# A change to a kernel

A Trainium2 kernel in raw Bass. Each change is traced through the code before it is run; then its result is given, and at the end why.

## The inputs

From the reference program:

~~~python
D_MODEL = 1024
BATCH = 1
SEQ = 256
DEPTH = 2
D_MIX = D_MODEL
D_CONV = D_MIX // 4
D_POOL = D_MIX // 4
D_ATTN = D_MIX // 2
N_HEADS = 4
HEAD_DIM = D_ATTN // (2 * N_HEADS)
V_DIM = 2 * HEAD_DIM
CONV_WIDTH = 31
POOL_WINDOWS = (2, 4, 8, 16)
N_POOL_GROUPS = len(POOL_WINDOWS)
POOL_GROUP_DIM = D_POOL // N_POOL_GROUPS
D_FF = 256 * ((8 * D_MODEL // 3 + 255) // 256)
D_IN = 2 * D_CONV + D_POOL + 3 * D_ATTN
Q_BLOCK = 128
NORM_EPS = 1e-6
GRID_W = 64
CTX_LEN = 256
N_EVEN = (DEPTH + 1) // 2
N_ODD = DEPTH // 2
EPS = 1e-6
FOURIER_GROUPS = 4
FOURIER_GROUP_DIM = 128
FOURIER_WIDTH = FOURIER_GROUPS * FOURIER_GROUP_DIM
CONV_GROUPS = 4
CONV_WIDTH_2 = 512
CONV_K = 3
EVEN_IN = FOURIER_WIDTH + 3 * CONV_WIDTH_2
EVEN_OUT = FOURIER_WIDTH + CONV_WIDTH_2
N_HEADS_2 = 16
N_KV_HEADS = 4
GQA_GROUP = N_HEADS_2 // N_KV_HEADS
HEAD_DIM_2 = 64
Q_DIM = N_HEADS_2 * HEAD_DIM_2
KV_DIM = N_KV_HEADS * HEAD_DIM_2
QKV_OUT = Q_DIM + 2 * KV_DIM
WINDOW = 128
ATT_BLOCK = 128
def setup_inputs(seed=0):
    out = dict(first_inputs(seed))
    for name, value in second_inputs(seed + 1).items():
        if name != "x":
            out[name + "_2"] = value
    return out
def setup_inputs(seed=0):
    import zlib
    import numpy as np
    out = dict(_drawn_inputs(seed))
    spreads = {}
    factors = {'ffn1_norm': 2.698,
     'conv_dw_bias': 2.738,
     'conv_ln_gain': 4.008,
     'conv_ln_bias': 4.471,
     'q_norm': 3.2,
     'k_norm': 3.308,
     'attn_subln': 3.243,
     'ffn2_norm': 3.976,
     'ctx_2': 2.675,
     'b_mod_2': 2.793,
     'norm_mix_g_2': 4.798,
     'norm_ffn_g_2': 12.941,
     'q_norm_g_2': 45.084,
     'k_norm_g_2': 51.369,
     'sink_logit_2': 8.0,
     'b_router_g_2': 34.945,
     'b_router_e_2': 50.732}
    for name, (base, spread) in spreads.items():
        noise = np.random.default_rng([zlib.crc32(name.encode()), seed]).standard_normal(out[name].shape)
        drawn = base * np.exp(spread * noise) if base else spread * noise
        out[name] = __import__('jax').numpy.asarray(drawn.astype(out[name].dtype))
    for name, factor in factors.items():
        out[name] = (out[name] * factor).astype(out[name].dtype)
    return out
~~~

## The kernel

This version passes the check below. Parts that the changes do not touch are left out, as marked.

~~~python
from contextlib import ExitStack
import concourse.bass as bass
import numpy as np
from concourse import mybir
ALU = mybir.AluOpType
ACT = mybir.ActivationFunctionType
X = mybir.AxisListType.X
F32 = mybir.dt.float32
F32R = mybir.dt.float32r
U32 = mybir.dt.uint32
I32 = mybir.dt.int32
P = 128
# ... lines 13 to 20 left out
BANK = 512
# ... lines 22 to 33 left out
TAP_STEPS = (CONV_W + 3) // 4
MIX_ORDER = (3, 4, 5, 6, 0, 1, 7, 8, 2)
ZW = SEQ + 4 * (TAP_STEPS - 1)
EXPERTS = 32
# ... lines 38 to 42 left out
BLK = 64
EXTRA = (16, 8)
BLOCKS = tuple(EXPERTS + e for e in EXTRA)
# ... lines 46 to 57 left out
def const_table():
# ... lines 59 to 65 left out
    put("tri", i[:, None] < i[None, :])
    put("iota", np.broadcast_to(i, (P, P)))
    put("tokid", 2 * (i[:, None] + P * (np.arange(8) % 4)[None, :]) + (np.arange(8) // 4)[None, :] - 4096)
    put("halfid", 8192 + (i >= BLK))
# ... lines 70 to 74 left out
    pos = np.stack([t // 64, t % 64], -1).astype(np.float32)
    ang = (pos[:, :, None] * freq).astype(np.float32).astype(np.float64)
# ... lines 77 to 86 left out
    for g, wd in enumerate(POOL_WINDOWS):
# ... lines 88 to 92 left out
def build(nc, A, out):
    G0 = panel_plan()
    _, CA = const_table()
    lam_init = [0.8 - 0.6 * float(np.exp(-0.3 * l)) for l in range(DEPTH)]
    slopes = [float(np.exp2(np.float32(-8.0 * (h + 1) / HEADS))) for h in range(HEADS)]
    mod_dram = nc.dram_tensor("mod_rows", (2, 2 * 6 * D), F32, kind="Internal").ap()
    h_dram = nc.dram_tensor("router_rows", (4 * P, D), F32, kind="Internal").ap()
    y_dram = nc.dram_tensor("expert_rows", (4 * P * 4, BANK), F32, kind="Internal").ap()
    R0, R1, R2, R3 = 0, 4096, 4096 + 3072, 4096 + 3072 + 3456
    with ExitStack() as ctx:
        def sb(name, shape, dt=F32):
            return ctx.enter_context(nc.sbuf_tensor(name, shape, dt))
        def sem(name):
            return ctx.enter_context(nc.semaphore(name))
# ... lines 107 to 117 left out
        K = sb("consts", [P, CA["resident"][1]])
        ones = sb("ones", [P, P])
# ... lines 120 to 138 left out
        rows_table = sb("row_of_slot", [P, BLOCKS[0]], U32)
        rows_col = sb("row_of_slot_col", [P, 2], U32)
        extra_id = sb("extra_expert", [P, EXTRA[0]], I32)
        ps = ctx.enter_context(nc.psum_tensor("ps", [P, 8, BANK], F32))
        psf = ps[:, :, :].rearrange("p b c -> p (b c)")
        def k(name):
            a, n = CA[name]
            return K[:, a:a + n]
        def w(a, n):
            return W[:, a:a + n]
        ident, tri, iota = k("ident"), k("tri"), k("iota")
# ... lines 150 to 152 left out
        post_rows = [w(R0, 2048).rearrange("p (t d) -> p t d", t=2), w(R2, 2048).rearrange("p (t d) -> p t d", t=2)]
        def norm_source(n):
            return {4: post_rows[0], 8: hrow, 9: hrow, 11: hrow}.get(n, xres)
        def square_out(n):
            return w(R1 + 2048, D) if n < 8 else w(R2 + 2048, D)
        def dve_square_out(n):
            return w(R1, D) if n <= 8 else w(R2 + 1024, D)
        def diag(n):
            a = R0 + 3584 if n < 8 else R3 + 2048 if n in (8, 10) else R2 + 1280
# ... lines 162 to 166 left out
        def hT_at(n, kk, s):
            width = 128 * NORMS[n]
            return slice(kk * width + s * 256, kk * width + s * 256 + 256)
# ... lines 170 to 172 left out
        tapw = [w(a, 1024).rearrange("p (q j m) -> p q j m", q=4, j=TAP_STEPS) for a in (R2 + 2048, R3)]
# ... lines 174 to 176 left out
        up = w(R2, 512).rearrange("p (t n) -> p t n", t=2)
        dT = w(R2 + 512, 512).rearrange("p (c n) -> p c n", c=2)
        sqt = w(R2 + 1024, 1024)
        qn = w(R2 + 2048, 1024)
# ... lines 181 to 192 left out
        osq = w(R2 + 1024, 512)
        on = w(R2 + 1536, 512)
# ... lines 195 to 197 left out
        mod_raw = w(R2, MOD_COLS)
        cond = w(R2 + MOD_COLS, KD * 32).rearrange("p (k m) -> p k m", k=KD)
# ... lines 200 to 209 left out
        prod = w(R2, 1024)
# ... lines 211 to 219 left out
        sq2 = w(R2, 2048)
# ... lines 221 to 232 left out
        yg = [w(a, 2048).rearrange("p (c n) -> p c n", c=2) for a in (R0, R0 + 2048, R1, R2)]
        def r(at, *shape):
            v = w(R2 + at, int(np.prod(shape)))
            return v if len(shape) == 1 else v.rearrange(
                {2: "p (a b) -> p a b", 3: "p (a b c) -> p a b c"}[len(shape)],
                **dict(zip("abc", shape)))
# ... lines 239 to 241 left out
        logitT = w(R2 + 2048, 512)
        r_gexp = r(144, 4, GROUPS)
        r_goh = r(160, 4, GROUPS)
        r_gcand = r(176, 4, GROUPS)
        r_gneg = r(192, 4, GROUPS)
        r_em = r(256, 4, EXPERTS)
        r_em2 = r(384, 4, EXPERTS)
# ... lines 249 to 255 stand in the diff
        r_nx = r(1312, EXPERTS)
        r_t1 = r(1344, EXPERTS)
        r_xs = r(1376, EXPERTS)
        r_shift = r(1408, EXPERTS)
# ... lines 260 to 263 left out
        r_sl = r(2544, 2, 4)
        r_sli = r(2552, 2, 4).bitcast(I32)
        r_blki = r(2560, 2, 4).bitcast(I32)
        r_ini = r(2568, 2, 4).bitcast(I32)
        r_blkf = r(2576, 2, 4)
        r_inf = r(2584, 2, 4)
        r_more = r(2592, EXPERTS, 7)
        r_blk = r(2816, 8, 48)
        r_onehot = r(256, 8, BLK)
# ... lines 273 to 280 left out
        w_ready = sem("w_ready")
        panel_done = sem("panel_done")
        x_landed = sem("x_landed")
        const_landed = sem("const_landed")
# ... lines 285 to 291 stand in the diff
        mod_stored = sem("mod_stored")
        gain_landed = sem("gain_landed")
        modb_landed = sem("mod_rows_landed")
        gate_landed = sem("gate_rows_landed")
# ... lines 296 to 303 left out
        hT_hi = sem("hT_hi_ready")
        hT_lo = sem("hT_ready")
        silu_ready = sem("silu_ready")
        act_ready = sem("activated_ready")
# ... lines 308 to 314 stand in the diff
        pool_copied = sem("pool_rows_then_diff_copied")
        pool_ps_ready = sem("pool_diff_then_product_ready")
        ln_sums_ready = sem("mean_then_variance_ready")
        ln_part_ready = sem("centred_square_then_ln_ready")
# ... lines 319 to 357 left out
        router_hi = sem("router_w_hi_ready")
        router_lo = sem("router_w_split")
        logit_ready = sem("logits_ready")
        logitT_copied = sem("logits_transposed_copied")
# ... lines 362 to 368 stand in the diff
        table_ready = sem("table_ready")
        xg_landed = [[sem(f"gathered_{m}_{i}") for i in range(2)] for m in range(DEPTH)]
        xgt_ready = sem("gathered_transposed")
        xT_ready = sem("gatheredT_ready")
# ... lines 373 to 394 left out
        NORMS = [2, 2, 2, 0, 2, 2, 2, 0, 4, 4, 4, 2]
# ... lines 396 to 441 left out
        def _(sp):
            def load(p, j, src, down=False):
# ... lines 444 to 447 left out
                dst, landed_in, _ = raw_slot(j)
                sp.dma_start(dst.rearrange("p (k n) -> p k n", k=2 if down else KD), src).then_inc(landed_in, 16)
            def cols(wt, c0):
                return wt.rearrange("(k p) n -> p k n", p=P)[:, :, bass.ds(c0, PC)]
            def rows(wt, k0):
                return wt.rearrange("(k p) n -> p k n", p=P)[:, bass.ds(k0, 2), :]
            sp.dma_start(xres[:, 0:2, :], A["x"][0].rearrange("(t p) d -> p t d", p=P)).then_inc(x_landed, 16)
            def mod_load(f, kk):
                l, c0 = divmod(f * MOD_COLS, 6 * D)
                sp.wait_ge(mod_free, KD * f + kk + 1)
                sp.dma_start(mod_raw, A["w_mod_2"][l][bass.ds(kk * P, P), c0:c0 + MOD_COLS]).then_inc(mod_landed, 16)
# ... lines 459 to 475 left out
            def panels(name, wt, starts):
                for j, c0 in enumerate(starts):
# ... lines 478 to 484 left out
            def moe(m):
                w1, w3 = (A[n][m].rearrange("e (p k) n -> p e (k n)", k=KD) for n in ("w1_2", "w3_2"))
                w2 = A["w2_2"][m].rearrange("e (p c) n -> p e (c n)", c=4)
                def part(wt, e, h):
                    return wt[:, bass.ds(e, 1), h * 2048:(h + 1) * 2048]
                def expert_load(y, back, x, src):
                    sp.wait_ge(expert_done, MAIN * m + y - back + 1)
                    first_load(x, src)
                def first_load(x, src):
                    sp.dma_start(expert_raw(m, x).rearrange("p (a n) -> p a n", a=1), src).then_inc(expert_landed[x], 16)
                def once_load(i, src):
                    sp.dma_start(once_raw(i).rearrange("p (a n) -> p a n", a=1), src).then_inc(once_landed, 16)
# ... lines 497 to 536 left out
                with sp.If(used > 0):
                    sp.wait_ge(expert_done, MAIN * (m + 1))
                    extra_loads(sp.value_load(extra_id[0:1, 0:1], min_val=0, max_val=EXPERTS - 1))
                    with sp.Fori(1, EXTRA[m]) as i:
                        e = sp.value_load(extra_id[0:1, bass.ds(i, 1)], min_val=0, max_val=EXPERTS - 1)
# ... lines 542 to 554 left out
        def _(pe):
            def product(dst, a, b, start, stop):
                pe.matmul(dst, a[0], b[0], start=start, stop=False)
                pe.matmul(dst, a[0], b[1], start=False, stop=False)
                return pe.matmul(dst, a[1], b[0], start=False, stop=stop)
# ... lines 560 to 573 left out
            def rows_product(p, lhs, nt, out_at):
                pe.wait_ge(w_ready, p + 1)
                wt = hi3(slot(p))
                for t in range(nt):
                    for kk in range(KD):
                        mm = product(out_at(t), lhs(kk, t), at(wt, slice(None), kk, slice(None)), kk == 0, kk == KD - 1)
# ... lines 580 to 638 left out
            def mix1(l):
# ... lines 640 to 643 left out
                def rows_part(b, t, dst, wait_h=False):
# ... lines 645 to 650 left out
                def rows_panel(b, bank, half, wait_h=False):
                    pe.wait_ge(w_ready, p + b + 1)
                    for t in range(2):
                        mm = rows_part(b, t, ps[:, bank + t, half * 256:half * 256 + 256], wait_h and t == 0)
# ... lines 655 to 707 left out
                def taps(c):
                    if c == 0:
                        pe.wait_ge(taps_landed, 32 * (l + 1))
# ... lines 711 to 733 left out
                def out_part(q, t, kks, first=False, last=False):
                    wt = hi3(slot(po + q))
                    for kk in kks:
                        mm = product(ps[:, 2 * q + t, 0:256], T(2048 + kk * 256 + t * P, P),
                                     at(wt, slice(None), kk, slice(None)), first and kk == kks[0], last and kk == kks[-1])
# ... lines 739 to 823 left out
            def even():
# ... lines 825 to 830 left out
                for s in (1, 0):
                    for t in (2 * s, 2 * s + 1):
                        for kk in range(KD):
                            if t % 2 == 0:
                                hT_wait(8, kk, s)
                            mm = product(ps[:, t, 0:256], hT4(kk, t), at(hi3(slot(p)), slice(None), kk, slice(None)),
# ... lines 837 to 839 left out
                def chans(pp, b0):
                    pe.wait_ge(w_ready, pp + 1)
                    for c in range(2):
                        for kk in range(KD):
                            mm = product(ps[:, b0 + c, :], at(hi3(slot(pp)), slice(None), kk, slice(c * P, (c + 1) * P)),
# ... lines 845 to 883 left out
                for t in range(4):
                    for kk in range(KD):
                        mm = product(ps[:, 2 * t + 1, 256:512], hT4(kk, t), at(hi3(slot(last)), slice(None), kk, slice(None)),
                                     kk == 0, kk == KD - 1)
                    mm.then_inc(panel_done if t == 3 else out_tile_done, 1)
            def moe(m):
                nt, n = TILES[m], 9 + 2 * m
                nb, b0 = BLOCKS[m], EXPERTS * m
# ... lines 892 to 895 left out
                for s in streams_of(n):
                    for kk in range(KD):
                        hT_wait(n, kk, s)
                        for part, half in enumerate((t_hi, t_lo)):
                            mm = pe.matmul(ps[0:2 * NLOG, 0, s * 256:s * 256 + 256], router_split(kk), half[:, hT_at(n, kk, s)],
                                           start=kk == 0 and part == 0, stop=kk == KD - 1 and part == 1)
                mm.then_inc(logit_ready, 1)
                pe.wait_ge(logitT_copied, m + 1)
                for t in range(nt):
# ... lines 905 to 922 stand in the diff
                    for kk in range(KD):
                        mm = pe.transpose(ps[:, par, kk * BLK:(kk + 1) * BLK], rows[:, kk, :], ident[0:BLK, 0:BLK])
                    return mm
                def up_half(par, h, w1, w3):
                    for j in range(4):
                        kk = 4 * h + j
                        first = pe.matmul(ps[0:BLK, 2 + par, :], xT[:, par, kk * BLK:(kk + 1) * BLK],
                                          w1[:, j * BANK:(j + 1) * BANK], start=kk == 0, stop=kk == KD - 1)
                        mm = pe.matmul(ps[BLK:P, 2 + par, :], xT[:, par, kk * BLK:(kk + 1) * BLK],
                                       w3[:, j * BANK:(j + 1) * BANK], start=kk == 0, stop=kk == KD - 1)
# ... lines 933 to 938 left out
                def down_half(par, h, w2):
                    for j in range(2):
                        c = 2 * h + j
                        for half in range(2):
                            mm = pe.matmul(ps[BLK * half:BLK * half + BLK, 6 + par, :], am[:, par, c * BLK:(c + 1) * BLK],
                                           w2[:, j * D + half * BANK:j * D + (half + 1) * BANK], start=c == 0, stop=c == 3)
# ... lines 945 to 999 left out
                with pe.If(used > 0):
                    pe.wait_ge(y_copied, b0 + EXPERTS)
                    with pe.Fori(0, EXTRA[m]) as i:
                        pe.wait_ge(ex_gathered[m], 16 * i + 16)
                        rows = xg[0:BLK, 0, :].rearrange("s (p k) -> s k p", k=KD)
                        for kk in range(KD):
                            mm = pe.matmul(ps[:, 0, kk * BLK:(kk + 1) * BLK], rows[:, kk, :], ident[0:BLK, 0:BLK],
# ... lines 1007 to 1023 left out
            def odd():
# ... lines 1025 to 1027 left out
                for t in range(2):
                    for kk in range(KD):
                        if t == 0:
                            hT_wait(10, kk)
                        mm = product(ps[:, 2 * t, 0:256], hT4(kk, t), at(hi3(slot(p)), slice(None), kk, slice(None)),
# ... lines 1033 to 1097 left out
        def _(act):
            def load(dst, src, s):
                act.dma_start(dst, src).then_inc(s, 16)
# ... lines 1101 to 1103 left out
            def split(p, j=None, i12=0):
                j = p if j is None else j
                src, landed_in, count = raw_slot(j)
# ... lines 1107 to 1109 left out
                act.copy(slot(j)[0], src).then_inc(w_hi_ready, 1)
            load(K[:, :], consts("resident"), ident_landed)
            load(gain_cols[:, :, :], A["gain_cols"], cond_landed)
            act.wait_ge(cond_zero, 2)
            load(cond[:, :, 0:2], A["cond_cols"], cond_landed)
            act.wait_ge(ones_ready, 1)
            def square(n, src, a, b, col):
                act.drain()
                return act.activation(square_out(n)[:, a:b], src[:, a:b], ACT.Square, scale=D ** -0.5,
# ... lines 1119 to 1139 left out
            def after_post(n):
# ... lines 1141 to 1150 left out
                square(n, rows[:, 1, :], BANK, D, 3).then_inc(sums_ready, 1)
            def norm(n, mid=None):
# ... lines 1153 to 1158 left out
                elif n in (1, 5):
# ... lines 1160 to 1162 left out
                    square(n, xres[:, 1, :], BANK, D, 1).then_inc(sums_ready, 1)
# ... lines 1164 to 1208 left out
            def mix1(l):
# ... lines 1210 to 1212 left out
                def head_squares(i):
                    act.wait_ge(panel_done, p + 2 * i + 2)
                    act.activation(sqt, psf[:, (4 + 2 * i) * BANK:(6 + 2 * i) * BANK], ACT.Square).then_inc(sq_ready, 1)
# ... lines 1216 to 1270 left out
                act.copy(w(R2, 512), ps[:, 1, :]).then_inc(pool_copied, 1)
# ... lines 1272 to 1275 left out
                act.copy(w(R2 + 512, 512), ps[:, 1, :]).then_inc(pool_copied, 1)
# ... lines 1277 to 1379 left out
            def moe(m):
# ... lines 1381 to 1461 left out
                for t in range(nt):
                    act.dma_start(yg[t].rearrange("p c n -> p (c n)"),
                                  y_dram.rearrange("(r c) n -> r (c n)", c=4)[t * P:(t + 1) * P, :]).then_inc(yg_landed[t], 16)
# ... lines 1465 to 1487 left out
            def odd():
# ... lines 1489 to 1499 left out
                act.activation(sq2, psf[:, 0:4 * BANK], ACT.Square).then_inc(sq_ready, 1)
# ... lines 1501 to 1504 left out
                act.activation(sq2[:, 0:1024], psf[:, 4 * BANK:6 * BANK], ACT.Square).then_inc(sq_ready, 1)
# ... lines 1506 to 1508 left out
                act.copy(w(R3 + 2048, 1024), psf[:, 6 * BANK:8 * BANK]).then_inc(v2_ready, 1)
# ... lines 1510 to 1532 left out
                def attended_hi(b):
                    act.wait_ge(o_ready, 16 + 4 * b + 4)
                    act.copy(t_hi[:, b * BANK:(b + 1) * BANK], ps[:, 4 + b, :]).then_inc(ao_hi, 1)
# ... lines 1536 to 1554 left out
        def _(dve):
# ... lines 1556 to 1583 left out
            dve.memset(early[:, :], 0.0).then_inc(cond_zero, 1)
            dve.memset(cond[:, :, :], 0.0).then_inc(cond_zero, 1)
# ... lines 1586 to 1588 left out
            dve.memset(ones[:, :], 1.0).then_inc(ones_ready, 1)
# ... lines 1590 to 1746 left out
            def head_norm(src, dst, nh, gain_row, scale, count, mid):
                dve.wait_ge(sq_ready, count)
                dve.tensor_reduce(ss[:, 0:nh], sqt.rearrange("p (h n) -> p h n", n=HD), X, ALU.add).then_inc(qks_ready, 1)
# ... lines 1750 to 1757 left out
            def mix1(l):
# ... lines 1759 to 1803 left out
                def centre():
                    dve.wait_ge(ln_sums_ready, 2 * l + 1)
                    dve.tensor_tensor(conv_acc, conv_acc, ps[:, 1, 0:256].unsqueeze(1).to_broadcast([P, 2, 256]), ALU.subtract)
# ... lines 1807 to 1811 left out
                def normalise():
# ... lines 1813 to 1817 left out
                    dve.tensor_tensor(conv_acc, conv_acc, sig[:, 1, :].unsqueeze(1).to_broadcast([P, 2, 256]),
# ... lines 1819 to 1825 left out
                def sub_sums(qt):
                    dve.wait_ge(osq_ready, 2 * l + qt + 1)
                    dve.tensor_reduce(ss[:, 32:36], osq.rearrange("p (h n) -> p h n", h=4), X, ALU.add).then_inc(oss_ready, 1)
                def sub_rows(qt):
# ... lines 1830 to 1837 left out
                    dve.scalar_tensor_tensor(o3, o3, 1.0 - lam_init[l],
                                             r1[:, 384:512].unsqueeze(1).to_broadcast([P, 4, P]),
# ... lines 1840 to 1847 left out
                head_norm(psf[:, 4 * BANK:6 * BANK], qn, 16, r1[:, 0:HD], HD ** -0.5, 2 * l + 1, p + 4)
                split(p + 5)
                dve.drain()
                head_norm(psf[:, 6 * BANK:8 * BANK], kn, 16, r1[:, HD:2 * HD], 1.0, 2 * l + 2, p + 6)
# ... lines 1852 to 1913 left out
            def gated_residual_4(first_panel):
# ... lines 1915 to 1917 left out
                parts = w(R2, 2048).rearrange("p (t n) -> p t n", t=4)
                sums = psf.rearrange("p (t n) -> p t n", t=4)
                a = slice(0, 512)
                pair = lambda v, s: v[:, s, a].unsqueeze(1).to_broadcast([P, 2, 512])
# ... lines 1922 to 1929 left out
                a = slice(512, D)
# ... lines 1931 to 1942 left out
            def gated_residual_2(first_panel):
# ... lines 1944 to 1946 left out
                parts = w(R2, 512).rearrange("p (t n) -> p t n", t=2)
                for q in range(4):
                    a = slice(q * 256, (q + 1) * 256)
                    pair = lambda v: v[:, 0, a].unsqueeze(1).to_broadcast([P, 2, 256])
# ... lines 1951 to 2001 left out
            def first_max(v, nt, width, mx, eq, cand, oh):
                iw = iota[:, 0:width].unsqueeze(1).to_broadcast([P, nt, width])
                dve.tensor_reduce(mx, v, X, ALU.max)
                dve.drain()
                dve.tensor_tensor(eq, v, spread(mx, [P, nt, width]), ALU.is_equal)
                dve.drain()
                dve.scalar_tensor_tensor(cand, eq, -1000.0, iw, ALU.mult, ALU.add)
                dve.drain()
                dve.tensor_reduce(r_s[:, 15, 0:nt], cand, X, ALU.min)
                dve.drain()
                dve.tensor_tensor(oh, cand, spread(r_s[:, 15, 0:nt], [P, nt, width]), ALU.is_equal)
# ... lines 2013 to 2018 stand in the diff
                    a = rest(v[:, :, 1, :], router_w[:, m, 4 * h:4 * h + 4, :], v[:, :, 0, :])
                a.then_inc(router_lo, 1)
                for s in streams_of(n):
                    hT_rest(n, s)
                dve.tensor_tensor(rs[:, 0:nt], rs[:, 0:nt], rt[:, 0:nt], ALU.mult)
                dve.drain()
                def normed_rows(tiles):
                    for t in tiles:
# ... lines 2027 to 2032 stand in the diff
                lp = ps[:, 1, 0:2 * nt * NLOG].rearrange("p (t s n) -> p t s n", t=nt, s=2)
                dve.tensor_tensor(lg, lp[:, :, 1, :], router_b[:, m, :].unsqueeze(1).to_broadcast([P, nt, NLOG]), ALU.add)
                dve.drain()
# ... lines 2036 to 2039 left out
                dve.tensor_tensor(r_gcand[:, 0:nt, :], lg[:, :, 0:GROUPS], spread(S(0), [P, nt, GROUPS]),
                                  ALU.subtract).then_inc(route_max_ready, 1)
# ... lines 2042 to 2044 left out
                oh1, oh2, cand = r_oh1[:, 0:nt, :], r_oh2[:, 0:nt, :], r_cand[:, 0:nt, :]
# ... lines 2046 to 2048 left out
                                      spread(r_gneg[:, t, :], [P, GROUPS, PER_GROUP]), ALU.add)
                dve.drain()
                first_max(em, nt, EXPERTS, S(1), em2, cand, oh1)
                dve.scalar_tensor_tensor(em2, oh1, -3 * BIG, em, ALU.mult, ALU.add)
# ... lines 2053 to 2060 stand in the diff
                dve.tensor_scalar(S(7), S(5), 1.0, None, ALU.add)
                dve.drain()
                dve.tensor_tensor(S(8), S(6), S(7), ALU.mult)
                dve.drain()
# ... lines 2065 to 2134 stand in the diff
                dve.tensor_tensor(ex, ix, bx(excl), ALU.is_ge)
                dve.tensor_tensor(ex2, ix, bx(incl), ALU.is_lt)
                dve.drain()
                dve.tensor_tensor(ex, ex, ex2, ALU.mult)
                dve.drain()
                dve.tensor_tensor(ex, ex, bx(iota[:, 0:32]), ALU.mult)
                dve.drain()
                dve.tensor_reduce(r_exid[:, 0:nx], ex, X, ALU.add)
                dve.drain()
                dve.tensor_copy(extra_id[:, 0:nx], r_exid[:, 0:nx])
                dve.tensor_copy(extra_used[0:1, m:m + 1], incl[0:1, EXPERTS - 1:EXPERTS])
# ... lines 2146 to 2184 left out
                if m == 0:
                    dve.wait_ge(modb_landed, MODB[2])
                    dve.scalar_tensor_tensor(scale_cols[:, :, :], scale_cols[:, :, :], 1.0,
                                             gain_cols[:, 7, :].unsqueeze(1).to_broadcast([P, 2, KD]), ALU.add, ALU.mult)
                    for i, (g, scale) in enumerate(((rows2[:, 0:HD], HD ** -0.5), (rows2[:, HD:2 * HD], 1.0))):
                        gh = g.rearrange("p (a h n) -> p a h n", a=2, h=2)
                        for j, f in enumerate(("cos", "sin")):
                            for t in range(2):
                                turn_t = rope_cs[:, 2 * i + j, t, :].rearrange("p (a h n) -> p a h n", a=2, h=2)
                                angles = k(f)[:, t * 32:(t + 1) * 32].rearrange("p (a n) -> p a n", a=2)
                                for half in range(2):
                                    dve.scalar_tensor_tensor(turn_t[:, :, half, :], angles, scale, gh[:, :, half, :],
# ... lines 2197 to 2224 left out
            def rope(x, turned, cos, sin):
# ... lines 2226 to 2228 left out
                half = lambda v, i: v.rearrange("p h (a i n) -> p h a i n", a=2, i=2)[:, :, :, i, :]
                dve.tensor_tensor(xc, x, cos.unsqueeze(1).to_broadcast(shape), ALU.mult)
                dve.tensor_tensor(xs, x, sin.unsqueeze(1).to_broadcast(shape), ALU.mult)
                dve.drain()
                dve.tensor_tensor(half(turned, 0), half(xc, 0), half(xs, 1), ALU.subtract)
                dve.tensor_tensor(half(turned, 1), half(xc, 1), half(xs, 0), ALU.add)
                dve.drain()
            def odd():
# ... lines 2237 to 2242 left out
                dve.tensor_reduce(ss[:, 0:32], sq2.rearrange("p (h n) -> p h n", n=HD), X, ALU.add).then_inc(qks_ready, 1)
# ... lines 2244 to 2253 left out
                dve.tensor_reduce(ss[:, 0:16], sq2[:, 0:1024].rearrange("p (h n) -> p h n", n=HD), X, ALU.add).then_inc(qks_ready, 1)
# ... lines 2255 to 2257 left out
                dve.tensor_tensor(k3, psf[:, 4 * BANK:6 * BANK].rearrange("p (h n) -> p h n", n=HD),
# ... lines 2259 to 2263 left out
                dve.tensor_tensor(k3[:, 8:16, :], k3[:, 8:16, :], rows2[:, HD:2 * HD].unsqueeze(1).to_broadcast([P, 8, HD]), ALU.mult)
# ... lines 2265 to 2295 left out
                def attended_rest(b):
                    dve.wait_ge(ao_hi, 4 + b + 1)
                    a = slice(b * BANK, (b + 1) * BANK)
# ... lines 2299 to 2310 left out
            moe(0)
            odd()
            moe(1)
        @block.gpsimd
# ... lines 2315 to 2320 stand in the diff
                    pool.tensor_copy(table_col[0:BLK, par:par + 1], table[0:BLK, bass.ds(b, 1)])
                    pool.drain()
                    return pool.indirect_dma_start(out=xg[0:BLK, par, :], out_offset=None, in_=h_dram,
                                                   in_offset=bass.IndirectOffsetOnAxis(ap=table_col[0:BLK, par:par + 1], axis=0),
                                                   bounds_check=nt * P - 1, oob_is_err=False)
                def rows_out(b, par):
                    pool.tensor_copy(rows_col[:, par:par + 1], rows_table[:, bass.ds(b, 1)])
                    pool.drain()
                    return pool.indirect_dma_start(out=y_dram, in_=ysb[:, par, :], in_offset=None,
                                                   out_offset=bass.IndirectOffsetOnAxis(ap=rows_col[:, par:par + 1], axis=0),
                                                   bounds_check=4 * nt * P - 1, oob_is_err=False)
# ... lines 2332 to 2369 left out
            def spread_glu(l):
                pool.wait_ge(glu_ready, 2 * l + 1)
                for sh in range(4):
                    for q in range(4):
                        pool.dma_start(zrep[32 * sh:32 * sh + 32, :, q, :],
                                       zpad[32 * q:32 * q + 32, :, sh:sh + ZW]).then_inc(zrep_landed, 16)
# ... lines 2376 to 2387 left out
            def load(dst, src, s):
                pool.dma_start(dst, src).then_inc(s, 16)
# ... lines 2390 to 2392 left out
            def load_taps(l):
                for c in range(2):
                    pool.wait_ge(qkt_ready, 2 * l + c + 1)
                    load(tapw[c].rearrange("p q j m -> p (q j m)"), A["tap_blocks"][l, c], taps_landed)
            pool.wait_ge(cond_zero, 2)
# ... lines 2398 to 2404 left out
            for half in range(2):
                load(pool_bd[64 * half:64 * half + 64, :, :, 64 * half:64 * half + 64].rearrange("p l c n -> p (l c) n"),
                     A["pool_w"].rearrange("l (c h) i o -> h i (l c) o", h=2)[half], const_landed)
# ... lines 2408 to 2427 left out
def kernel(**inputs):
# ... lines 2429 to 2431 left out
    I = {n: np.asarray(v) for n, v in inputs.items()}
    def cols(v):
        return v.reshape(v.shape[0], -1, P).transpose(0, 2, 1)
    L = DEPTH
    a["cols1"] = np.ascontiguousarray(np.concatenate(
        [cols(I["conv_dw_bias"]), cols(I["conv_ln_gain"]), cols(I["conv_ln_bias"]), cols(I["pool_scale"])],
        axis=2).transpose(1, 0, 2))
    step = np.pad(I["conv_dw"], ((0, 0), (0, 4 * TAP_STEPS - CONV_W), (0, 0))).reshape(L, TAP_STEPS, 4, 2, 4, 32)
    blocks = np.zeros((L, 2, 4, 32, 4, TAP_STEPS, 32), np.float32)
    i = np.arange(32)
    blocks[:, :, :, i, :, :, i] = step.transpose(5, 0, 3, 2, 4, 1)
    a["tap_blocks"] = np.ascontiguousarray(blocks.reshape(L, 2, P, 4 * TAP_STEPS * 32))
    a["rows1"] = np.ascontiguousarray(np.concatenate(
        [I["q_norm"], I["k_norm"], I["lambda_q1"], I["lambda_k1"], I["lambda_q2"], I["lambda_k2"],
         I["attn_subln"]], axis=1).reshape(-1))
# ... lines 2447 to 2450 left out
    a["router_w"] = np.ascontiguousarray(
        np.concatenate([I["w_router_g_2"], I["w_router_e_2"]], axis=2).reshape(L, KD, P, NLOG).transpose(2, 0, 1, 3))
    a["router_b"] = np.ascontiguousarray(
        np.concatenate([I["b_router_g_2"], I["b_router_e_2"]], axis=1).reshape(-1))
# ... lines 2455 to 2468 left out
~~~

## The check

Each version is built for the chip and then run in the instruction-level simulator with its race detector on. The run must end, and the outputs must be finite and agree with the reference within bounds. A version can fail by a data race, a semaphore race, a deadlock, NaN or inf, wrong values, a read of memory that it has not written, or a refusal by the build. The simulator fills memory that was never written with NaN and refuses most reads of bytes that still belong to an earlier tile.

## Change 1, to the kernel above

~~~diff
--- before.py
+++ after.py
@@ -249,7 +249,10 @@
         r_cand = r(512, 4, EXPERTS)
         r_oh1 = r(640, 4, EXPERTS)
         r_oh2 = r(768, 4, EXPERTS)
-        r_mem = r(896, 4, EXPERTS)
+        r_oh = w(R2 + 640, 256).rearrange("p (k t n) -> p k t n", k=2, t=4)
+        r_chosen = w(R2 + 256, 256).rearrange("p (k t n) -> p k t n", k=2, t=4)
+        r_mem = r(3200, 5, EXPERTS)
+        r_before = r(896, 4, EXPERTS)
         r_slot = r(1024, 4, EXPERTS)
         r_tmp = r(1152, 4, EXPERTS)
         r_cnt = r(1280, EXPERTS)
@@ -285,7 +288,7 @@
         cond_landed = sem("cond_landed")
         bmod_landed = sem("bmod_landed")
         ones_ready = sem("ones_ready")
-        cond_zero = sem("cond_cleared")
+        cond_zero = sem("cond_cleared_then_no_row_ids")
         ident_landed = sem("resident_consts_landed")
         cond_ready = sem("cond_ready")
         mod_copied = sem("mod_copied")
@@ -308,7 +311,7 @@
         x_ready = sem("residual_ready")
         act_mix_ready = sem("sigmoid_then_lambda_exp_ready")
         glu_ready = sem("glu_then_lambda_dots_ready")
-        taps_landed = sem("conv_taps_landed")
+        taps_landed = sem("conv_taps_then_empty_scatter_landed")
         zrep_landed = sem("shifted_glu_landed")
         convps_ready = sem("conv_product_ready")
         conv_ready = sem("conv_ready")
@@ -362,7 +365,7 @@
         extra_ready = sem("extra_experts_ready")
         route_max_ready = sem("group_then_top_max_ready")
         route_exp_ready = sem("group_then_top_exp_ready")
-        member_ready = sem("membership_ready")
+        member_ready = sem("membership_then_tiles_before_ready")
         pos_ready = sem("positions_ready")
         onehot_ready = sem("slot_onehots_ready")
         tps_ready = sem("table_product_ready")
@@ -905,18 +908,18 @@
                     mm = pe.transpose(ps[:, 1, 2 * t * NLOG:2 * (t + 1) * NLOG], logitT[0:2 * NLOG, t * P:(t + 1) * P],
                                       ident[0:2 * NLOG, 0:2 * NLOG])
                 mm.then_inc(logit_ready, 1)
-                pe.wait_ge(member_ready, m + 1)
-                for t in range(nt + 1):
-                    for u in range(min(t + 1, nt)):
-                        mm = pe.matmul(ps[:, 1, t * 32:(t + 1) * 32], tri if u == t else ones[:, :], r_mem[:, u, :],
-                                       start=u == 0, stop=u == min(t, nt - 1))
-                mm.then_inc(pos_ready, 1)
+                span = EXPERTS * (nt + 1)
+                pe.wait_ge(member_ready, 2 * m + 1)
+                pe.matmul(ps[:, 1, 0:span], tri, r_mem[:, 0:nt + 1, :].rearrange("p t n -> p (t n)"), start=True, stop=False)
+                pe.wait_ge(member_ready, 2 * m + 2)
+                pe.matmul(ps[:, 1, EXPERTS:span], ones[:, :], r_before[:, 0:nt, :].rearrange("p t n -> p (t n)"),
+                          start=False, stop=True).then_inc(pos_ready, 1)
                 pe.wait_ge(onehot_ready, m + 1)
-                for i in range(2 * nt):
-                    for half in range(2):
-                        mm = pe.matmul(ps[BLK * half:BLK * half + BLK, 2, 0:nb], r_onehot[:, i, :], r_blk[:, i, 0:nb],
+                for half in range(2):
+                    for i in range(2 * nt):
+                        mm = pe.matmul(ps[BLK * half:BLK * half + BLK, 2 + half, 0:nb], r_onehot[:, i, :], r_blk[:, i, 0:nb],
                                        start=i == 0, stop=i == 2 * nt - 1)
-                mm.then_inc(tps_ready, 1)
+                    mm.then_inc(tps_ready, 1)
                 pe.wait_ge(table_ready, m + 1)
                 def turn(par):
                     rows = xg[0:BLK, par, :].rearrange("s (p k) -> s k p", k=KD)
@@ -2013,6 +2016,9 @@
                 dve.drain()
             def moe(m):
                 nt, n, nb, b0, nx = TILES[m], 9 + 2 * m, BLOCKS[m], EXPERTS * m, EXTRA[m]
+                if m == 0:
+                    dve.tensor_copy(rows_col[:, 0:1], k("halfid"))
+                    dve.drain().then_inc(cond_zero, 1)
                 dve.wait_ge(router_hi, m + 1)
                 for h, half in enumerate((t_hi, t_lo)):
                     v = half[:, T_ROUTER:T_ROUTER + 8 * NLOG].rearrange("p (k s n) -> p k s n", k=4, s=2)
@@ -2027,6 +2033,7 @@
                         dve.scalar_tensor_tensor(hrow[:, t, :], hrow[:, t, :], rs[:, t:t + 1], sh_rows[:, t // 2, :],
                                                  ALU.mult, ALU.add).then_inc(rows_ready, 1)
                 normed_rows(range(2))
+                dve.memset(r_mem[:, nt, :], 0.0)
                 S = lambda i: r_s[:, i, 0:nt]
                 lg = r_logit[:, 0:nt, :]
                 dve.wait_ge(logit_ready, 2 * m + 2)
@@ -2053,8 +2060,71 @@
                 dve.drain()
                 first_max(em2, nt, EXPERTS, S(2), r_tmp[:, 0:nt, :], cand, oh2)
                 dve.tensor_tensor(S(4), S(2), S(1), ALU.subtract).then_inc(route_max_ready, 1)
-                dve.tensor_tensor(r_mem[:, 0:nt, :], oh1, oh2, ALU.add).then_inc(member_ready, 1)
+                dve.tensor_tensor(r_mem[:, 0:nt, :], oh1, oh2, ALU.add)
+                dve.drain().then_inc(member_ready, 1)
+                dve.tensor_copy(r_before[:, 0, :], r_mem[:, 0, :])
+                pairs = r_mem[:, 0:nt, :].rearrange("p (a b) n -> p a b n", b=2)
+                dve.tensor_tensor(r_before[:, 1:nt:2, :], pairs[:, :, 0, :], pairs[:, :, 1, :], ALU.add)
+                if m == 0:
+                    dve.drain()
+                    dve.tensor_tensor(r_before[:, 2, :], r_before[:, 1, :], r_mem[:, 2, :], ALU.add)
+                    dve.tensor_tensor(r_before[:, 3, :], r_before[:, 1, :], r_before[:, 3, :], ALU.add)
+                dve.drain().then_inc(member_ready, 1)
                 normed_rows(range(2, nt))
+                dve.wait_ge(pos_ready, m + 1)
+                pos = r_tmp[:, 0:nt, :]
+                dve.tensor_copy(pos, ps[:, 1, 0:nt * 32].rearrange("p (t n) -> p t n", t=nt))
+                dve.tensor_copy(r_cnt, ps[:, 1, nt * 32:nt * 32 + 32])
+                dve.drain()
+                more = r_more[:, :, 0:2 * nt - 1]
+                dve.scalar_tensor_tensor(more, iota[:, 1:2 * nt].unsqueeze(1).to_broadcast([P, EXPERTS, 2 * nt - 1]), float(BLK),
+                                         r_cnt.unsqueeze(2).to_broadcast([P, EXPERTS, 2 * nt - 1]), ALU.mult, ALU.is_lt)
+                dve.drain()
+                dve.tensor_reduce(r_nx, more, X, ALU.add)
+                dve.drain()
+                src = r_nx
+                for sh, dst in zip((1, 2, 4, 8, 16), (r_xs, r_t1, r_xs, r_t1, r_xs)):
+                    dve.tensor_copy(dst[:, 0:sh], src[:, 0:sh])
+                    dve.tensor_tensor(dst[:, sh:], src[:, sh:], src[:, 0:EXPERTS - sh], ALU.add)
+                    dve.drain()
+                    src = dst
+                incl, excl = r_xs, r_t1
+                dve.tensor_tensor(excl, incl, r_nx, ALU.subtract)
+                dve.drain()
+                dve.tensor_tensor(r_shift, excl, iota[:, 0:32], ALU.subtract)
+                dve.drain()
+                dve.tensor_scalar(r_shift, r_shift, float(EXPERTS - 1), float(BLK), ALU.add, ALU.mult)
+                dve.drain()
+                bc = lambda v: v.unsqueeze(1).to_broadcast([P, nt, EXPERTS])
+                sl = r_slot[:, 0:nt, :]
+                dve.scalar_tensor_tensor(sl, pos, float(BLK), bc(r_shift), ALU.is_ge, ALU.mult)
+                dve.drain()
+                dve.tensor_tensor(sl, sl, pos, ALU.add)
+                dve.drain()
+                dve.scalar_tensor_tensor(sl, bc(iota[:, 0:32]), float(BLK), sl, ALU.mult, ALU.add)
+                dve.drain()
+                chosen = r_chosen[:, :, 0:nt, :]
+                dve.tensor_tensor(chosen, r_oh[:, :, 0:nt, :], sl.unsqueeze(1).to_broadcast([P, 2, nt, EXPERTS]), ALU.mult)
+                dve.drain()
+                dve.tensor_reduce(r_sl[:, :, 0:nt], chosen, X, ALU.add)
+                dve.drain()
+                dve.tensor_copy(r_sli[:, :, 0:nt], r_sl[:, :, 0:nt])
+                dve.drain()
+                dve.tensor_scalar(r_ini[:, :, 0:nt], r_sli[:, :, 0:nt], BLK - 1, None, ALU.bitwise_and)
+                dve.tensor_scalar(r_blki[:, :, 0:nt], r_sli[:, :, 0:nt], 6, None, ALU.logical_shift_right)
+                dve.drain()
+                dve.tensor_copy(r_inf[:, :, 0:nt], r_ini[:, :, 0:nt])
+                dve.tensor_copy(r_blkf[:, :, 0:nt], r_blki[:, :, 0:nt])
+                dve.drain()
+                tokid = k("tokid").rearrange("p (k t) -> p k t", k=2)
+                onehots = r_onehot[:, 0:2 * nt, :].rearrange("p (k t) n -> p k t n", k=2)
+                dve.tensor_tensor(onehots, iota[:, 0:BLK].unsqueeze(1).unsqueeze(1).to_broadcast([P, 2, nt, BLK]),
+                                  r_inf[:, :, 0:nt].unsqueeze(3).to_broadcast([P, 2, nt, BLK]), ALU.is_equal)
+                for kk in range(2):
+                    for t in range(nt):
+                        dve.tensor_scalar(r_blk[:, kk * nt + t, 0:nb], iota[:, 0:nb], r_blkf[:, kk, t:t + 1],
+                                          tokid[:, kk, t:t + 1], ALU.is_equal, ALU.mult)
+                dve.drain().then_inc(onehot_ready, 1)
                 dve.wait_ge(route_exp_ready, 2 * m + 1)
                 dve.tensor_reduce(S(6), r_gexp[:, 0:nt, :], X, ALU.add)
                 dve.wait_ge(route_exp_ready, 2 * m + 2)
@@ -2065,70 +2135,15 @@
                 dve.reciprocal(gates[:, 0, 0:nt], S(8))
                 dve.drain()
                 dve.tensor_tensor(gates[:, 1, 0:nt], gates[:, 0, 0:nt], S(5), ALU.mult)
-                dve.wait_ge(pos_ready, m + 1)
-                pos = r_tmp[:, 0:nt, :]
-                dve.tensor_copy(pos, ps[:, 1, 0:nt * 32].rearrange("p (t n) -> p t n", t=nt))
-                dve.tensor_copy(r_cnt, ps[:, 1, nt * 32:nt * 32 + 32])
-                dve.drain()
-                more = r_more[:, :, 0:2 * nt - 1]
-                dve.scalar_tensor_tensor(more, iota[:, 1:2 * nt].unsqueeze(1).to_broadcast([P, EXPERTS, 2 * nt - 1]), float(BLK),
-                                         r_cnt.unsqueeze(2).to_broadcast([P, EXPERTS, 2 * nt - 1]), ALU.mult, ALU.is_lt)
-                dve.drain()
-                dve.tensor_reduce(r_nx, more, X, ALU.add)
-                dve.drain()
-                src = r_nx
-                for sh, dst in zip((1, 2, 4, 8, 16), (r_xs, r_t1, r_xs, r_t1, r_xs)):
-                    dve.tensor_copy(dst[:, 0:sh], src[:, 0:sh])
-                    dve.tensor_tensor(dst[:, sh:], src[:, sh:], src[:, 0:EXPERTS - sh], ALU.add)
-                    dve.drain()
-                    src = dst
-                incl, excl = r_xs, r_t1
-                dve.tensor_tensor(excl, incl, r_nx, ALU.subtract)
-                dve.drain()
-                dve.tensor_tensor(r_shift, excl, iota[:, 0:32], ALU.subtract)
-                dve.drain()
-                dve.tensor_scalar(r_shift, r_shift, float(EXPERTS - 1), float(BLK), ALU.add, ALU.mult)
-                dve.drain()
-                bc = lambda v: v.unsqueeze(1).to_broadcast([P, nt, EXPERTS])
-                sl = r_slot[:, 0:nt, :]
-                dve.scalar_tensor_tensor(sl, pos, float(BLK), bc(r_shift), ALU.is_ge, ALU.mult)
-                dve.drain()
-                dve.tensor_tensor(sl, sl, pos, ALU.add)
-                dve.drain()
-                dve.scalar_tensor_tensor(sl, bc(iota[:, 0:32]), float(BLK), sl, ALU.mult, ALU.add)
-                dve.drain()
-                for kk, oh in enumerate((oh1, oh2)):
-                    dve.tensor_tensor(cand, oh, sl, ALU.mult)
-                    dve.drain()
-                    dve.tensor_reduce(r_sl[:, kk, 0:nt], cand, X, ALU.add)
-                    dve.drain()
-                for kk in range(2):
-                    dve.tensor_copy(r_sli[:, kk, 0:nt], r_sl[:, kk, 0:nt])
-                dve.drain()
-                for kk in range(2):
-                    dve.tensor_scalar(r_blki[:, kk, 0:nt], r_sli[:, kk, 0:nt], 6, None, ALU.logical_shift_right)
-                    dve.tensor_scalar(r_ini[:, kk, 0:nt], r_sli[:, kk, 0:nt], BLK - 1, None, ALU.bitwise_and)
-                dve.drain()
-                for kk in range(2):
-                    dve.tensor_copy(r_blkf[:, kk, 0:nt], r_blki[:, kk, 0:nt])
-                    dve.tensor_copy(r_inf[:, kk, 0:nt], r_ini[:, kk, 0:nt])
-                dve.drain()
-                def per_slot(v, width):
-                    return v[:, :, 0:nt].unsqueeze(3).to_broadcast([P, 2, nt, width])
-                def along(v, width):
-                    return v[:, 0:width].unsqueeze(1).unsqueeze(1).to_broadcast([P, 2, nt, width])
-                onehots = r_onehot[:, 0:2 * nt, :].rearrange("p (k t) n -> p k t n", k=2)
-                blocks = r_blk[:, 0:2 * nt, 0:nb].rearrange("p (k t) n -> p k t n", k=2)
-                dve.tensor_tensor(onehots, along(iota, BLK), per_slot(r_inf, BLK), ALU.is_equal)
-                dve.tensor_tensor(blocks, along(iota, nb), per_slot(r_blkf, nb), ALU.is_equal)
-                dve.drain()
-                dve.tensor_tensor(blocks, blocks, per_slot(k("tokid").rearrange("p (k t) -> p k t", k=2), nb), ALU.mult)
-                dve.drain().then_inc(onehot_ready, 1)
-                dve.wait_ge(tps_ready, m + 1)
-                dve.tensor_scalar(rows_table[:, 0:nb], ps[:, 2, 0:nb], 2.0, k("halfid"), ALU.mult, ALU.add)
-                dve.drain()
+                def rows_of_half(half):
+                    a = slice(BLK * half, BLK * half + BLK)
+                    dve.wait_ge(tps_ready, 2 * m + half + 1)
+                    dve.tensor_scalar(rows_table[a, 0:nb], ps[a, 2 + half, 0:nb], 2.0, k("halfid")[a, :], ALU.mult, ALU.add)
+                    dve.drain()
+                rows_of_half(0)
                 dve.tensor_scalar(table[0:BLK, 0:nb], rows_table[0:BLK, 0:nb], 2, None, ALU.logical_shift_right)
                 dve.drain().then_inc(table_ready, 1)
+                rows_of_half(1)
                 ix = spread(iota[:, 0:nx], [P, nx, EXPERTS])
                 ex, ex2 = r_ex[:, 0:nx, :], r_ex2[:, 0:nx, :]
                 bx = lambda v: v.unsqueeze(1).to_broadcast([P, nx, EXPERTS])
@@ -2315,6 +2330,12 @@
         def _(pool):
             def moe(m):
                 nt, b0 = TILES[m], EXPERTS * m
+                if m == 0:
+                    pool.wait_ge(cond_zero, 3)
+                    pool.indirect_dma_start(out=y_dram, in_=K[:, 0:BANK], in_offset=None,
+                                            out_offset=bass.IndirectOffsetOnAxis(ap=rows_col[:, 0:1], axis=0),
+                                            bounds_check=4 * nt * P - 1, oob_is_err=False).then_inc(taps_landed, 16)
+                    pool.wait_ge(taps_landed, 16 * (4 + 1))
                 pool.wait_ge(table_ready, m + 1)
                 pool.wait_ge(h_stored, 64 if m == 0 else 96)
                 def rows_in(b, par):
~~~

### Trace

1. Hunks in order.
- Views: `r_oh` at R2+640, `r_chosen` at R2+256, `r_mem` moved to R2+3200 with 5 rows, `r_before` on R2+896.
- Three semaphore labels change: `cond_zero`, `taps_landed`, `member_ready`.
- PE: position sums become two matmuls in bank 1; the table product uses bank 2 for half 0 and bank 3 for half 1, with `tps_ready` raised twice.
- DVE at the start of `moe(0)`: `rows_col` gets `halfid`, and `cond_zero` rises.
- DVE: a memset of `r_mem[:, nt, :]`, two `member_ready` increments, and `r_before`.
- DVE: the slot arithmetic moves ahead of the gates; `r_blk` is built by `tensor_scalar`.
- DVE: `rows_of_half` replaces one read of bank 2; `table_ready` rises between the halves.
- Pool: a scatter into `y_dram` on `taps_landed`, in `moe(0)` only.

2. Views. `r_oh` covers 640..896, so k=0 is `r_oh1` (640..768) and k=1 is `r_oh2` (768..896). `r_chosen` covers 256..512, which is `r_em` plus `r_em2`. `r_before` covers 896..1024, below `r_slot`. `r_mem` covers 3200..3360; `r_blk` ends at 2816+384 = 3200, and R3 starts 3456 above R2. `square_out` (2048..3072) and `tapw` (2048..3072) do not reach it. The left-out scratch views must fit from 1440 to 2544, and 64+512+512+16 = 1104 for `r_s`, `r_ex`, `r_ex2`, `r_exid` fills exactly that gap. None of these views overlaps `r_mem`.

3. Is the prefix sum the same? The old slot t held tri·mem[t] plus ones·mem[u] for u<t; slot nt held ones over all.
- New first matmul: tri over rows 0..nt, with row nt zero.
- New second matmul: ones·before[t-1] into slots 1..nt.
- For nt=4: before[0]=mem0, `r_before[:, 1:nt:2, :]` sets before[1]=mem0+mem1 and before[3]=mem2+mem3. After a drain, before[2]=before[1]+mem2, and before[3] adds before[1].
- For nt=2: `1:2:2` is one element and `pairs` has a=1; before[1]=mem0+mem1.
The sums agree, and counts are exact in fp32.

4. Bank 1 flags. `start=True` writes columns 0..160 and sets their bits; `start=False` on 32..160 finds the bits set and adds. The Trainium skill's PSUM page says `first_mm` clears the bank's bits and a later matmul without it accumulates. Columns 0..32 never get a stop of their own, but that page says `last_mm` has no observable effect on hardware. Sizes 160 and 128 are under 512. The logits formerly in bank 1 were read through `lp` and drained before `member_ready`.

5. `member_ready`: two drains per layer give 1,2 then 3,4, while PE waits 2m+1 and 2m+2. Row nt is memset before several drains, hence landed before the first increment. For m=1, row 2 is cleared anew over the old mem2. All increments come from DVE in order. DVE then waits `pos_ready` m+1, whose increment sits on the second matmul. No cycle.

6. Does moving the slot arithmetic above the `route_exp_ready` waits lose an ordering with ACT? Between the route signals, ACT works on `r_gexp`, `r_gcand` (below 192) and rows of `r_s`; DVE now writes 256..768, 1024..1440 and 2544..3200. These are disjoint. ACT's earlier squares in 2048..3072 precede `rs`, which DVE used for `normed_rows`. `logitT` up to 2560 overlaps `r_sl`, but PE's transposes raised `logit_ready`, which DVE waited on. The gates still follow both waits. Closed on the printed lines.

7. Overlaps inside the moved code. `chosen` reads `r_oh` and writes 256..512 after `em` and `em2` are finished. The reduce is drained before `r_onehot` (256..768) overwrites `chosen` and `r_oh1`. `r_ini` and `r_blki` read the drained `r_sli`. `r_tmp` as `pos` replaces the drained `eq`. Each dependent pair has a drain between. Shapes [P,2,nt,32] have the same rank as the one-hot operands.

8. `r_blk`: `is_equal` against `r_blkf[:, kk, t:t+1]`, then `mult` by `tokid[:, kk, t:t+1]`. Both pointer scalars are fp32 [P,1], and the Vector page requires the same dtype of two in one instruction. Index kk·nt+t gives 0..7, or 0..3 for nt=2, matching PE's i and the onehots' (k t). The `tokid` columns are also k·4+t. The values are the same as before.

9. Table product. Half 0 goes to partitions 0..63 of bank 2, half 1 to 64..127 of bank 3, each its own start/stop group. DVE reading bank 2 while PE writes bank 3 cannot collide: different banks. `tps_ready` is 1,2 then 3,4 against waits 2m+half+1. Earlier contents of bank 3 were normalised transposes; PE passed `hT_wait` for every kk and s before the logits.

10. Empty scatter. `halfid` gives 8192 or 8193 in U32 and `bounds_check` is 4·4·128−1 = 2047, so every row is skipped with `oob_is_err=False`. DVE's drain raises `cond_zero` to 3, and Pool waits 3. The older waits of 2 need the two memsets, which come first on the same engine. The source `K[:, 0:BANK]` needs 512 columns: ident, tri and iota give 384, cos and sin 128, with more besides. K was read by DVE through `halfid` before the signal.

11. `taps_landed`: two loads per layer, 64 after both, and the scatter makes 80 = 16·(4+1). PE waits 32 and 64. Could the scatter meet the 64 early? DVE raises the third `cond_zero` only in `moe(0)`, after both mix layers consumed the convolutions, so no. Pool's wait for 80 also frees `rows_col` before `rows_out` rewrites it.

12. The early `table_ready`. The table uses only rows 0..63, so gathering may begin. But `rows_of_half(1)` still reads bank 3 and writes `rows_table[64:128]`. What orders PE's `up_half(1, ...)` into `ps[..., 2 + par, :]`, and Pool's `rows_out`? For `rows_out`, the output needs the activated product first; a DVE step after `rows_of_half(1)` would order it. For bank 3, PE needs block 1 gathered, transposed and copied under `xT_ready` first; the copying engine is in left-out lines. If DVE copies either block's transpose before PE's first write to bank 3, order follows from its queue. If ACT alone copies, it would not. The printed lines do not show the gap, so this stays open without becoming a finding.

13. Legality of the halves. `ps[64:128, 3, 0:nb]`, `halfid[64:128]` and `rows_table[64:128]` all start at partition 64, with one PSUM tensor input. The drain before the shift by 2 protects `rows_table[0:64]`. Nothing is refused.

14. Weighing. The arithmetic, bits, counts and overlaps all close. The riskiest new access is DVE's read of bank 3 after `table_ready`; what must close it is DVE's in-order work feeding PE before the par=1 product, and that is left out. A data race there is the main alternative. The forecast is a pass.

Verdict before the run: it passes the check (chance of passing: 75 in 100).

### Result

The version failed with a data race.

~~~text
PsumBankConflict: PSUM bank conflict (core 0): PE WRITE(ps) and the earlier DVE READ(ps) both use PSUM bank 3, partitions 64-95, and nothing orders them: the earlier instruction is DVE instruction #944 and engine PE is only synchronized with DVE instructions through #943.
Prior Instruction I-15507 : DVE TensorScalarPtr wait:S[table_product_ready]>=2 out=[dt.uint32@row_of_slot_set+3072:[[48, 64], [1, 48]]] in=[dt.float32@ps_set+263680:[[4096, 64], [1, 48]], 2, dt.float32@consts_set+50120:[[777, 64], [1, 1]]] op0=AluOpType.mult reverse0=False op1=AluOpType.add reverse1=False apply_transpose=False is_tensor_scalar_addr=False is_scalar_tensor_tensor=False is_tensor_tensor_scan=False negate_second_output=False 
Current Instruction I-10118 :  PE Matmult out=[dt.float32@ps_set+263680:[[4096, 64], [1, 512]]] in=[dt.float32@expert_ahead_set+2048:[[12288, 128], [1, 512]], dt.float32@work_set+2560:[[16768, 128], [1, 64]]] start_tensor_calc=True stop_tensor_calc=False tile_size=(128, 64) tile_position=(0, 64) 
~~~

## Trying a fix

Step 12 left this race open: DVE #944, the bank 3 read, follows #943, the shift by 2 that the `table_ready` drain covers, PE's last synchronisation before the `up_half` matmul. A repair needs a signal after `rows_of_half(1)`, awaited inside `up_half`; `member_ready` serves, and early gathering stays. Step 12's `rows_table[64:128]` likely follows.

~~~diff
--- before.py
+++ after.py
@@ -910,7 +910,7 @@
                 mm.then_inc(logit_ready, 1)
                 span = EXPERTS * (nt + 1)
-                pe.wait_ge(member_ready, 2 * m + 1)
+                pe.wait_ge(member_ready, 3 * m + 1)
                 pe.matmul(ps[:, 1, 0:span], tri, r_mem[:, 0:nt + 1, :].rearrange("p t n -> p (t n)"), start=True, stop=False)
-                pe.wait_ge(member_ready, 2 * m + 2)
+                pe.wait_ge(member_ready, 3 * m + 2)
                 pe.matmul(ps[:, 1, EXPERTS:span], ones[:, :], r_before[:, 0:nt, :].rearrange("p t n -> p (t n)"),
                           start=False, stop=True).then_inc(pos_ready, 1)
@@ -928,4 +928,6 @@
                     return mm
                 def up_half(par, h, w1, w3):
+                    if h == 0:
+                        pe.wait_ge(member_ready, 3 * m + 3)
                     for j in range(4):
                         kk = 4 * h + j
@@ -2145,4 +2147,5 @@
                 dve.drain().then_inc(table_ready, 1)
                 rows_of_half(1)
+                dve.drain().then_inc(member_ready, 1)
                 ix = spread(iota[:, 0:nx], [P, nx, EXPERTS])
                 ex, ex2 = r_ex[:, 0:nx, :], r_ex2[:, 0:nx, :]
~~~

DVE now raises `member_ready` three times a layer, 1 to 3 and then 4 to 6, the third after the bank 3 read has drained. PE waits for it before the first matmul into bank 2 or 3. DVE's wait for `tps_ready` is met earlier by PE, so no cycle forms. The next layer's increments depend on later logits. The remaining risks are a left-out wait on `member_ready` and another fault that this one hid. Chance of passing: 87 in 100.

The patched version passed the check.

The run confirms the order in the simulator; the patched version was not run on a chip. It cures the reported fault with more order than the bank 3 race needs: the wait is not limited to par 1, so block 0's product also waits and loses its overlap with `rows_of_half(1)`. That wait may also help to order block 0's `rows_out`, which reads `rows_table[64:128]`; the printed lines do not show whether another signal already does so. The forecast's "first matmul into bank 2 or 3" is wrong: the table product writes both earlier; the wait precedes `up_half`'s matmuls. The repair also did not need its wait inside `up_half`: any wait that puts PE's next write to bank 3 after the read would do.

## Why change 1 failed

The Trainium skill's PSUM page decides it: two engines' accesses to one bank and quadrant must be ordered, even at different addresses. Before the change, the only DVE read of the table product, in bank 2, was drained before `table_ready`, which protected it from the expert writes. On a chip the missing order is real, and an overlap would raise `PSUM_COLLISION` and spoil data; whether gather latency usually hides it is not run.

The trace in hindsight. Step 12 found the exact pair, asking what orders `up_half(1, ...)` after `rows_of_half(1)`, then left it "open without becoming a finding"; step 14 forecast a pass by supposing that DVE work stood in between. No printed line gave such an order. The printed facts pointed the other way: `table_ready` was moved ahead of a bank 3 read, and `2 + par` reuses that bank. An unclosed order on a path the change itself opened should have outweighed the pass.

Step 9 checked bank 3 against earlier contents and against PE's own product, but not the next writer. Step 12 is right that a DVE step after `rows_of_half(1)` would order `rows_out`, but the printed lines do not show that such a step exists. Step 10's count for K needs no guess: the message shows a row of 777 columns, above 512. Step 3's and step 5's sums recount correctly; the patched version raises `member_ready` three times a layer in place of step 5's two.

To carry over. When a ready signal is moved ahead of a PSUM read, find the next access to that bank and quadrant by another engine, and name the wait or chain of waits that orders it after the read. If the code has none, it is a race; if lines are left out and the printed ones show none, count the race as the leading risk.
